# A change to a kernel

A Trainium2 kernel in Tile. Each change is traced through the code before it is run; then its result is given, and at the end why.

## The inputs

From the reference program:

~~~python
D_MODEL = 2048
BATCH = 1
SEQ = 256
DEPTH = 2
CHUNK = 64
Q_BLOCK = 128
EPS = 1e-6
CONV_WIDTH = 4
ML_HEADS = 4
ML_DV = D_MODEL // ML_HEADS
ML_DK = ML_DV // 2
ML_WIDTH = ML_HEADS * ML_DV
SSM_HEAD_DIM = 64
SSM_WIDTH = D_MODEL
SSM_HEADS = SSM_WIDTH // SSM_HEAD_DIM
SSM_GROUPS = 4
SSM_STATE = 128
SSM_CONV_CH = SSM_WIDTH + 2 * SSM_GROUPS * SSM_STATE
ATT_HEADS = D_MODEL // 128
ATT_HEAD_DIM = 128
ATT_WIDTH = ATT_HEADS * ATT_HEAD_DIM
KV_RANK = 512
IDX_HEADS = 16
IDX_DIM = 64
TOPK_MAX = 256
REL_BUCKETS = 32
REL_MAX_DIST = 128
GDN_QK_HEADS = D_MODEL // 128
GDN_V_HEADS = 2 * GDN_QK_HEADS
GDN_HEAD_DIM = 128
GDN_QK_WIDTH = GDN_QK_HEADS * GDN_HEAD_DIM
GDN_V_WIDTH = GDN_V_HEADS * GDN_HEAD_DIM
GDN_CONV_CH = 2 * GDN_QK_WIDTH + GDN_V_WIDTH
SPLIT_AB = (ML_HEADS * ML_DK, ML_HEADS * ML_DK, ML_WIDTH, ML_WIDTH, ML_WIDTH, ML_HEADS, ML_HEADS,
            SSM_WIDTH, SSM_CONV_CH, SSM_HEADS)
IN_AB = sum(SPLIT_AB)
OUT_AB = ML_WIDTH + SSM_WIDTH
~~~

The reference program's inputs, by name, type and shape:

~~~text
x: float32 [1, 256, 2048]
rel_bias: float32 [32, 16]
ab_norm: float32 [1, 2048]
ab_w_in: float32 [1, 2048, 13352]
ab_ml_b_i: float32 [1, 4]
ab_ml_b_f: float32 [1, 4]
ab_ml_norm: float32 [1, 2048]
ab_ssm_conv_w: float32 [1, 4, 3072]
ab_ssm_conv_b: float32 [1, 3072]
ab_ssm_dt_bias: float32 [1, 32]
ab_ssm_a_log: float32 [1, 32]
ab_ssm_d: float32 [1, 32]
ab_ssm_norm: float32 [1, 2048]
ab_w_out: float32 [1, 4096, 2048]
cd_norm: float32 [1, 2048]
cd_w_in: float32 [1, 2048, 18064]
cd_kv_norm: float32 [1, 512]
cd_w_uk: float32 [1, 512, 16, 128]
cd_w_uv: float32 [1, 512, 16, 128]
cd_gdn_conv_w: float32 [1, 4, 8192]
cd_gdn_dt_bias: float32 [1, 32]
cd_gdn_a_log: float32 [1, 32]
cd_gdn_norm: float32 [1, 128]
cd_w_out: float32 [1, 6144, 2048]
final_norm: float32 [2048]
~~~

## The kernel

This version passes the check below. Parts that the changes do not touch are left out, as marked.

~~~python
from contextlib import ExitStack
import concourse.bass as bass
import concourse.tile as tile
from concourse import mybir
from concourse.masks import make_identity
from concourse._compat import with_exitstack
F32 = mybir.dt.float32
F32R = mybir.dt.float32r
I32 = mybir.dt.int32
AF = mybir.ActivationFunctionType
OP = mybir.AluOpType
PSUM = bass.MemoryType.PSUM
DRAM = bass.MemoryType.DRAM
T = 256
D = 2048
EPS = 1e-6
AQ, AK, AV, AO, AZ, AI, AFG, AZB, AXBC, ADT = 0, 1024, 2048, 4096, 6144, 8192, 8196, 8200, 10248, 13320
# ... lines 18 to 22 left out
KG, WR, WS = 4, 3, 2
PAD, SHIFT = 64, {"h": (8, 24), "c": (32, 48), "u": (0, 0)}
# ... lines 25 to 31 left out
def rel_segments():
    def bucket(r):
        n = abs(r)
        b = n if n < REL_EXACT else REL_EXACT - 1 + sum(n >= f for f in LARGE_FROM)
        return b + (REL_HALF if r > 0 else 0)
    segs = []
    for i in range(383):
# ... lines 39 to 41 left out
        else:
            segs.append([i, i + 1, b])
    return segs
@with_exitstack
def trunk(ctx, tc, x, rel_bias, ab_norm, ab_w_in, ab_ml_b_i, ab_ml_b_f, ab_ml_norm, ab_ssm_conv_w,
# ... lines 47 to 50 left out
    V, A, G = nc.vector, nc.scalar, nc.gpsimd
    ticking = []
    class PE:
        @staticmethod
        def matmul(*args, **kw):
            return held(nc.tensor.matmul(*args, **kw))
        @staticmethod
        def transpose(*args, **kw):
            return held(nc.tensor.transpose(*args, **kw))
    def held(ins):
        return tc.keep_in_program_order(ins) if ticking else ins
    x, out = x[0], out[0]
    ab_w_in, ab_w_out, cd_w_in, cd_w_out = ab_w_in[0], ab_w_out[0], cd_w_in[0], cd_w_out[0]
    w_uk = cd_w_uk[0].rearrange("r h d -> r (h d)")
    w_uv = cd_w_uv[0].rearrange("r h d -> r (h d)")
    cp = ctx.enter_context(tc.tile_pool(name="cp", bufs=1))
    wp = ctx.enter_context(tc.tile_pool(name="wp", bufs=3))
    ps = ctx.enter_context(tc.tile_pool(name="ps", bufs=4, space=PSUM))
# ... lines 69 to 77 stand in the diff
    V.memset(tri, 1.0)
    G.affine_select(tri[:, 0:128], tri[:, 0:128], pattern=[[1, 128]], compare_op=OP.is_ge, fill=0.0, base=0, channel_multiplier=-1)
    ones = tri[:, 128:256]
    def mx(name):
        return ps.tile([128, 512], F32, name=name, tag="mx")
    def transpose(dst, src):
        PE.transpose(dst, src, ident[:src.shape[0], :src.shape[0]])
    def columns(name, vecs, pool=None, queue=nc.sync):
        n = sum(r for _, r in vecs)
        col = (pool or cp).tile([128, n], F32, name=name)
        done = 0
        while done < n:
            m = min(128, n - done)
            raw = wp.tile([128, 512], F32, name=name + "_raw", tag="cy", bufs=2)[:, 0:128]
            at = 0
            for v, r in vecs:
                lo, hi = max(at, done), min(at + r, done + m)
                if lo < hi:
                    queue.dma_start(raw[lo - done:hi - done], v[lo - at:hi - at])
                at += r
            pt = mx(name + "_ps")
            transpose(pt[:, :m], raw[:m])
            V.tensor_copy(col[:, done:done + m], pt[:, :m])
            done += m
# ... lines 102 to 110 stand in the diff
        q = wp.tile([128, 32], F32, name="nrq", tag="nrq", bufs=1)[:p, :n]
        V.tensor_scalar(v, src, scalar1=scale, scalar2=EPS, op0=OP.mult, op1=OP.add)
        V.tensor_scalar(q.bitcast(I32), v.bitcast(I32), scalar1=1, scalar2=None, op0=OP.logical_shift_right)
        V.tensor_scalar(dst.bitcast(I32), q.bitcast(I32), scalar1=-1, scalar2=0x5F3759DF, op0=OP.mult, op1=OP.add)
        for _ in range(3):
# ... lines 116 to 121 stand in the diff
            if next(gen, "end") == "end":
                bg.remove(gen)
    def drain(gen):
        for _ in gen:
            pass
        bg.remove(gen)
    steps = []
    scaling = {"gen": iter(()), "done": 8, "wait": None}
    def scaled_to(n):
        while scaling["done"] < n:
            next(scaling["gen"], None)
            scaling["done"] += 1
    def tick():
        if scaling["wait"] is not None and scaling["done"] < 8:
            scaling["wait"] -= 1
            if scaling["wait"] <= 0:
                scaled_to(scaling["done"] + 1)
                scaling["wait"] = 2
        ticking.append(True)
        if steps and next(steps[0], "end") == "end":
            steps.pop(0)
        ticking.clear()
    def lag(n):
        for _ in range(n):
            yield
    def flush():
        while steps:
# ... lines 149 to 181 stand in the diff
            w = load_w(src, r0 + g * 128, KG, [(c0, n, 0)], n, shift)
            if g + KG == nk:
                order = [(k, t) for t in range(2) for k in range(KG)]
# ... lines 185 to 195 stand in the diff
        pts = [ps.tile([128, 512], F32, name=f"pf{b}", tag="pt") for b in range((nb + 1) // 2)]
# ... lines 197 to 206 stand in the diff
                    scaled_to(i // 2 + 1)
                bs = slice(b * 128, b * 128 + 128)
                pt = pts[b // 2][:, b % 2 * 256:b % 2 * 256 + 256]
                PE.matmul(pt, wh[:, k, bs], xt[:, i, 0:256], start=g + k == 0 and b % 2 == 0, stop=False)
                PE.matmul(pt, wh[:, k, bs], xt[:, i, 256:512], start=False, stop=False)
                PE.matmul(pt, wl[:, k, bs], xt[:, i, 0:256], start=False, stop=last and k == m - 1 and (b % 2 == 1 or b == nb - 1))
                if at % nb == nb - 1:
                    tick()
        return pts
    def to_unit(pt, unit, k0, nk, gains):
        src = pt[:, :nk * 256].rearrange("p (k t) -> p k t", k=nk)
        if gains is None or len(gains) == 1:
            hi, lo = unit[:, k0:k0 + nk, 0:256], unit[:, k0:k0 + nk, 256:512]
            if gains is None:
                A.copy(hi, src)
                V.tensor_tensor(lo, src, hi.bitcast(F32), op=OP.subtract)
            else:
                A.activation(hi, src, AF.Copy, scale=gains[0])
                V.scalar_tensor_tensor(lo, src, gains[0], hi.bitcast(F32), op0=OP.mult, op1=OP.subtract)
        else:
            for i in range(nk):
                hi, lo = unit[:, k0 + i, 0:256], unit[:, k0 + i, 256:512]
                A.activation(hi, src[:, i], AF.Copy, scale=gains[i])
                V.scalar_tensor_tensor(lo, src[:, i], gains[i], hi.bitcast(F32), op0=OP.mult, op1=OP.subtract)
    def turning(y, unit, k0, nk, gains):
        for i in range(0, nk, 2):
            pt = mx("turn")
            for j in range(2):
                for t in range(2):
                    transpose(pt[:, j * 256 + t * 128:j * 256 + t * 128 + 128], y[:, t, (i + j) * 128:(i + j) * 128 + 128])
            g = gains if gains is None or len(gains) == 1 else gains[i:i + 2]
            to_unit(pt, unit, k0 + i, 2, g)
            yield
# ... lines 240 to 246 stand in the diff
        dg = pool.tile([128, 2, 128], F32, name="dg", tag="dg")
        rb = pool.tile([128, 256], F32, name="rb", tag="rb")
        xg = [pool.tile([128, 8, 256], F32, name=f"xg{i}", tag=tag) for i, tag in enumerate(("Dt", "KD"))]
        def split(i):
            both, part = slice(i * 2, i * 2 + 2), xg[i // 4][:, i % 4 * 2:i % 4 * 2 + 2]
            A.copy(hT[:, both, 0:256], part)
            V.tensor_tensor(hT[:, both, 256:512], part, hT[:, both, 0:256].bitcast(F32), op=OP.subtract)
        def turned(i):
            pt = mx("xt")
            for j in range(2):
                k = i * 2 + j
                for t in range(2):
                    transpose(pt[:, j * 256 + t * 128:j * 256 + t * 128 + 128], xr[:, t, k * 128:k * 128 + 128])
                src, dst, g = pt[:, j * 256:j * 256 + 256], xg[k // 8][:, k % 8], gain[:, k:k + 1]
                if j == 0:
                    A.activation(dst, src, AF.Copy, scale=g)
                else:
                    V.tensor_scalar(dst, src, scalar1=g, scalar2=None, op0=OP.mult)
            split(i)
        def squares(c):
            xc = xr[:, :, c * 512:c * 512 + 512]
            junk = wp.tile([128, 512], F32, name="junk", tag="cy", bufs=2)
            A.activation(junk, xc[:, 0], AF.Square, accum_out=ss[:, 0, c:c + 1])
            junk2 = wp.tile([128, 512], F32, name="junk2", tag="cy", bufs=2)
            V.scalar_tensor_tensor(junk2, xc[:, 1], 1.0, xc[:, 1], op0=OP.mult, op1=OP.mult, accum_out=ss[:, 1, c:c + 1])
        def root():
            V.tensor_reduce(s1, ss, axis=mybir.AxisListType.X, op=OP.add)
            rsqrt(rs, s1, 1.0 / D)
            for t in range(2):
                V.tensor_scalar(dg[:, t], ident, scalar1=rs[:, t:t + 1], scalar2=None, op0=OP.mult)
        def factor():
            yield from lag(at)
            rbp = mx("rbp")
            for t in range(2):
                PE.matmul(rbp[:, t * 128:t * 128 + 128], ones, dg[:, t], start=True, stop=True)
            A.copy(rb, rbp[:, 0:256])
        def rescaled():
            for i in range(8):
                both = xg[i // 4][:, i % 4 * 2:i % 4 * 2 + 2]
                V.tensor_tensor(both, both, rb.unsqueeze(1).to_broadcast([128, 2, 256]), op=OP.mult)
# ... lines 287 to 321 stand in the diff
        q = pool.tile([128, n], F32, name="l1q", tag=tag + "q")[:p]
        A.activation(e, z, AF.Abs)
        A.activation(e, e, AF.Exp, scale=-1.0)
        V.tensor_scalar(q, e, scalar1=2.0, scalar2=None, op0=OP.add)
        V.reciprocal(q, q)
        V.tensor_tensor(e, e, q, op=OP.mult)
        V.tensor_tensor(q, e, e, op=OP.mult)
        V.tensor_scalar(dst, q, scalar1=1.0 / 17, scalar2=None, op0=OP.mult)
        for c in (15, 13, 11, 9, 7, 5, 3):
# ... lines 331 to 370 stand in the diff
        V.tensor_scalar(gcol[:, G_ML:G_ML + 16], gcol[:, G_ML:G_ML + 16], scalar1=0.25, scalar2=None, op0=OP.mult)
        V.tensor_scalar(gcol[:, G_SSM:G_SSM + 16], gcol[:, G_SSM:G_SSM + 16], scalar1=0.5, scalar2=None, op0=OP.mult)
        V.tensor_scalar(gcol[:, G_GDN:G_GDN + 1], gcol[:, G_GDN:G_GDN + 1], scalar1=0.5, scalar2=None, op0=OP.mult)
        xconv = taps[0]
        bi = mp.tile([4, 1], F32, name="bi")
        nc.sync.dma_start(bi, ab_ml_b_i.rearrange("a n -> n a"))
        gbias, nea = [mp.tile([128, 36], F32, name=n) for n in ("gbias", "neab")]
# ... lines 378 to 384 stand in the diff
        RT = mp.tile([128, 2, 128], F32, name="RT")
        R2T = mp.tile([128, 2, 128], F32, name="R2T")
        enm = mp.tile([128, 2, 4], F32, name="enm")
# ... lines 388 to 396 stand in the diff
        bytok = lambda r: r.rearrange("p (t c) -> p t c", t=2)
        V.tensor_scalar(R[0:4], R[0:4], scalar1=bi, scalar2=None, op0=OP.add)
        za, lg = [gt.tile([128, 72], F32, name=n) for n in ("za", "lg")]
        V.tensor_tensor(bytok(za), bytok(pt[:, 0:128])[:, :, 28:64], gbias.unsqueeze(1).to_broadcast([128, 2, 36]), op=OP.add)
        V.tensor_scalar(bytok(za)[:, :, 0:4], bytok(za)[:, :, 0:4], scalar1=-1.0, scalar2=None, op0=OP.mult)
        log1p_exp_neg_abs(lg, za, gt, "ab")
        V.tensor_scalar(za, za, scalar1=0.0, scalar2=0.5, op0=OP.max, op1=OP.mult)
        V.tensor_tensor(za, za, lg, op=OP.add)
        V.tensor_scalar(RT[:, :, 32:64], bytok(za)[:, :, 4:36], scalar1=2.0, scalar2=None, op0=OP.mult)
        V.tensor_tensor(RT[:, :, 64:100], bytok(za), nea.unsqueeze(1).to_broadcast([128, 2, 36]), op=OP.mult)
        cums = mx("cums")
        for r0, c0, n in ((0, 64, 4), (32, 68, 32)):
            PE.matmul(cums[r0:r0 + n, 0:256], RT[:, 0, c0:c0 + n], tri, start=True, stop=False)
            PE.matmul(cums[r0:r0 + n, 128:256], RT[:, 1, c0:c0 + n], tri[:, 0:128], start=False, stop=True)
        R2 = gt.tile([128, 256], F32, name="R2")
        V.memset(R2, 0.0)
        V.tensor_tensor(R2[0:4], R[0:4], cums[0:4, 0:256], op=OP.subtract)
# ... lines 414 to 425 left out
        V.tensor_tensor(brow, cums[0:4, 0:256], crow, op=OP.add)
# ... lines 427 to 431 left out
        pt = mx("R2Tp")
        for t in range(2):
            transpose(pt[:, t * 128:t * 128 + 128], R2[:, t * 128:t * 128 + 128])
        V.tensor_copy(R2T, pt[:, 0:256].rearrange("p (t c) -> p t c", t=2))
        V.tensor_scalar(enm, R2T[:, :, 64:68], scalar1=-1.0, scalar2=88.0, op0=OP.mult, op1=OP.min)
# ... lines 437 to 446 stand in the diff
            def decays(g):
                cbm = sp.tile([128, 2, 128], F32, name="cbm", tag="cbm")
                cbo = sp.tile([128, 128], F32, name="cbo", tag="cbo", bufs=2)
                f = sp.tile([128, 2, 8], F32, name="f", tag="f", bufs=2)
                pt = mx("cbp")
                PE.matmul(pt[:, 0:256], BC[:, g, 0:128], BC[:, 4 + g], start=True, stop=True)
                PE.matmul(pt[:, 256:384], BC[:, g, 128:256], BC[:, 4 + g, 128:256], start=True, stop=True)
# ... lines 454 to 459 left out
                A.activation(cbo, pt[:, 128:256], AF.Copy, scale=0.25)
                heads8 = slice(32 + g * 8, 40 + g * 8)
                V.tensor_tensor(f[:, 0], Ab[:, :, 127], R2T[:, 0, heads8], op=OP.subtract)
                V.tensor_tensor(f[:, 1], R2T[:, 1, heads8], Ab[:, :, 127], op=OP.subtract)
                V.tensor_scalar(f, f, scalar1=0.0, scalar2=None, op0=OP.min)
                A.activation(f, f, AF.Exp)
                V.tensor_tensor(f[:, 0], f[:, 0], RT[:, 0, heads8], op=OP.mult)
                for h in range(8):
                    for c in range(2):
                        ab = Ab[:, h, c * 128:c * 128 + 128]
                        V.tensor_scalar(ab, ab, scalar1=R2T[:, c, 32 + g * 8 + h:33 + g * 8 + h], scalar2=0.0, op0=OP.subtract, op1=OP.min)
                    if h % 4 == 3:
                        A.activation(Ab[:, h - 3:h + 1], Ab[:, h - 3:h + 1], AF.Exp)
# ... lines 473 to 479 left out
            def heads(g, xf, zb, gated):
                xs = sp.tile([128, 2, 512], F32, name="xs", tag="xs")
# ... lines 482 to 516 left out
                ss = sp.tile([128, 2], F32, name="sss", tag="sss")
                rs = sp.tile([128, 2], F32, name="srs", tag="srs")
# ... lines 519 to 524 left out
                if g % 2 == 0:
                    units_b.append(yp.tile([128, 8, 512], F32R, name=f"ub{g // 2}", tag="u"))
# ... lines 527 to 530 left out
            for g in range(4):
# ... lines 532 to 534 left out
                for b in range(2):
                    xf.append(sp.tile([128, 512], F32, name="xf", tag="xf", bufs=2))
# ... lines 537 to 548 left out
        with tc.tile_pool(name="lp", bufs=1) as lp:
            ended = []
            def memory(h, qk, now):
                E = lp.tile([128, 384], F32, name="E", tag="E")
# ... lines 553 to 556 left out
                kq = mx("kq")
# ... lines 558 to 581 left out
                ss = lp.tile([128, 2], F32, name="lss", tag="lss", bufs=2)
                for t in range(2):
# ... lines 584 to 589 left out
                    junk = lp.tile([128, 512], F32, name="ljunk", tag="ljunk")
# ... lines 591 to 593 left out
                rs = lp.tile([128, 2], F32, name="lrs", tag="lrs", bufs=2)
# ... lines 595 to 607 left out
                if h % 2 == 0:
                    units_a.append(yp.tile([128, 8, 512], F32R, name=f"ua{h // 2}", tag="u"))
# ... lines 610 to 613 left out
            rb = mp.tile([32, 16], F32, name="rb")
# ... lines 615 to 625 left out
            for h in range(4):
                pts = proj_feat(ab_w_in, 0, X, [(AQ + h * 256, 256, 0), (AK + h * 256, 256, 256)])
                qk = lp.tile([128, 4, 256], F32, name="qk", tag="qk", bufs=2)
                for b in range(2):
                    A.copy(qk[:, b * 2:b * 2 + 2].rearrange("p b t -> p (b t)"), pts[b])
                now = {}
                steps.append(memory(h, qk, now))
                pts = proj_tok(ab_w_in, 0, X, AV + h * 512)
                v = lp.tile([128, 2, 512], F32, name="v", tag="v", bufs=2)
                A.copy(v[:, 0], pts[0])
                V.tensor_copy(v[:, 1], pts[1])
                now["v"] = v
                pts = proj_tok(ab_w_in, 0, X, AO + h * 512)
# ... lines 639 to 641 left out
                for t in range(2):
                    A.activation(og[:, t], pts[t], AF.Tanh, scale=0.5)
                now["o"] = og
                pts = proj_tok(ab_w_in, 0, X, AZ + h * 512)
# ... lines 646 to 656 left out
            gconv = columns("gconv", [(rows(cd_gdn_conv_w[0, i]), 64) for i in range(4)])
# ... lines 658 to 660 left out
    if stop == "ab":
        nc.sync.dma_start(out.rearrange("(t p) d -> p t d", p=128), xr)
        return
    with ExitStack() as st:
# ... lines 665 to 671 stand in the diff
        Dd = dp.tile([128, 32, 256], F32, name="Dd")
        KDd = dp.tile([32, 2, 128, 128], F32, name="KDd")
        Wd = dp.tile([128, 64, 64], F32, name="Wd")
# ... lines 675 to 679 left out
        iqT = kq.tile([128, 8, 256], F32, name="iqT")
        for i in range(2):
            pts = proj_feat(cd_w_in, 0, X, [(CIQ + i * 512, 512, 0)], raw=i == 0)
            for b in range(2):
                dst = iqT[:, i * 4 + b * 2:i * 4 + b * 2 + 2]
                if i == 0:
                    V.tensor_tensor(dst, pair(pts[b]), rb.unsqueeze(1).to_broadcast([128, 2, 256]), op=OP.mult)
                else:
                    A.copy(dst, pair(pts[b]))
            flush()
        dtb, nea = [kq.tile([128, 32], F32, name=n) for n in ("dtb", "nea")]
        for dst, src in ((dtb, cd_gdn_dt_bias), (nea, cd_gdn_a_log)):
            nc.sync.dma_start(dst, bass.AP(tensor=src.tensor, offset=src.offset, ap=[[0, 128], [1, 32]]))
        A.activation(nea, nea, AF.Exp)
        V.tensor_scalar(nea, nea, scalar1=-2.0, scalar2=None, op0=OP.mult)
        pts = proj_feat(cd_w_in, 0, X, [(CB, 64, 0), (CIW, 16, 64), (CIK, 64, 128), (CIK, 64, 192)])
        ikT = kq.tile([128, 2, 256], F32, name="ikT")
        G.memset(ikT, 0.0)
# ... lines 698 to 703 left out
        sc = kq.tile([128, 384], F32, name="sc")
# ... lines 705 to 760 left out
        def top():
# ... lines 762 to 765 left out
            for c0, n in ((0, 128), (128, 256)):
                cs = slice(c0, c0 + n)
                for i in range(8):
                    src = sc if i == 0 else work
# ... lines 770 to 782 left out
        def pairs(i, kc):
# ... lines 784 to 793 left out
            k0 = kq.tile([128, 4, 128], F32, name="k0", tag="k0", bufs=2)
            KD = kq.tile([128, 8, 256], F32, name="KD", tag="KD")
            junk = kq.tile([128, 128], F32, name="kjunk", tag="kjunk")
            for j in range(4):
# ... lines 798 to 804 left out
                for c in range(2):
                    cs = slice(c * 128, c * 128 + 128)
# ... lines 807 to 824 left out
        pts = proj_tok(cd_w_in, 0, X, CKV)
# ... lines 826 to 831 left out
        V.tensor_scalar(nrk, rk, scalar1=-1.0, scalar2=None, op0=OP.mult)
# ... lines 833 to 835 left out
        pt = mx("rkp")
# ... lines 837 to 843 left out
        at = ExitStack()
        tp = at.enter_context(tc.tile_pool(name="tp", bufs=1))
        sv = ExitStack()
        sp = sv.enter_context(tc.tile_pool(name="sv", bufs=1))
# ... lines 848 to 931 left out
        def new_unit():
            units.append(yp.tile([128, 8, 512], F32R, name=f"uc{len(units)}", tag="u"))
        def out_unit(u, then=None, cols=range(4)):
            out_proj(cd_w_out, u * 1024, units[u], then, cols)
        attended = []
        for g in range(4):
# ... lines 938 to 953 left out
            def attend(g, qd, kd, vd, zc):
# ... lines 955 to 979 left out
                def turned(h):
                    pp = mx("pp")
                    for b in range(3):
                        transpose(pp[:, b * 128:b * 128 + 128], L[h][:, b * 128:b * 128 + 128])
                    L[h] = ap.tile([128, 384], F32, name="PT", tag="PT", bufs=2)
                    A.copy(L[h], pp[:, 0:384])
                def values(h):
                    hs, b, at = slice(h * 128, h * 128 + 128), h // 2, h % 2 * 256
# ... lines 988 to 1011 left out
        with tc.tile_pool(name="gp", bufs=1) as gp:
# ... lines 1013 to 1025 left out
            for i in range(4):
# ... lines 1027 to 1047 left out
                for s in range(2):
# ... lines 1049 to 1051 left out
                    k0 = gp.tile([128, 2, 128], F32, name="k0g", tag="k0g", bufs=2)
# ... lines 1053 to 1062 left out
                    def scores(s, h0, kT, QD, Wt):
                        pq = mx("pq")
                        for j in range(2):
                            for c in range(2):
                                cs = slice(c * 128, c * 128 + 128)
# ... lines 1068 to 1087 left out
                    for b in range(2):
                        vf.append(gp.tile([128, 512], F32, name="vf", tag="vf", bufs=2))
# ... lines 1090 to 1092 left out
                    def delta(s, h0, qc, kT, k0, QD, Wt, vf, o, z, rq, rq2):
# ... lines 1094 to 1107 left out
                        for c in range(2):
                            cs = slice(c * 128, c * 128 + 128)
# ... lines 1110 to 1133 left out
                            if c == 0:
# ... lines 1135 to 1138 left out
                                pS = mx("pS")
                                for j in range(2):
                                    js = slice(j * 256, j * 256 + 256)
                                    PE.matmul(pS[:, js], k0[:, j], u[:, js], start=True, stop=True)
# ... lines 1143 to 1145 left out
                            else:
                                V.tensor_tensor(o[:, 1], po, o[:, 1], op=OP.add)
                        sso = gp.tile([128, 8], F32, name="sso", tag="sso", bufs=2)
                        for c in range(2):
                            for h in range(4):
                                A.activation(v[:, c, hsl[h]], o[:, c, hsl[h]], AF.Square, accum_out=sso[:, c * 4 + h:c * 4 + h + 1])
                        dup = lambda r: r.rearrange("p (c j) -> p c j", c=2)[:, :, s * 2:s * 2 + 2].unsqueeze(3).to_broadcast([128, 2, 2, 2])
# ... lines 1153 to 1155 left out
                        rsqrt(ys, sso, 1.0 / 128)
# ... lines 1157 to 1163 left out
                        yield from turning(o, units[-1], s * 4, 4, [gcol[:, G_GDN:G_GDN + 1]])
                    flush()
                    steps.append(delta(s, h0, qc, kT, k0, QD, Wt, vf, o, z, rq, rq2))
                    if i <= 2:
                        out_unit(i + 1, cols=(0, 1) if s == 0 else (2, 3))
            flush()
# ... lines 1170 to 1205 stand in the diff
        'cd_gdn_a_log', 'cd_gdn_norm', 'cd_w_out', 'final_norm']
_OUTS = [((1, 256, 2048), 'float32')]
def kernel(**inputs):
    import numpy as _np
# ... lines 1210 to 1215 left out
    for name in _INS:
        a = _np.ascontiguousarray(inputs[name])
        arrays[f"in_{name}_dram"] = a
        args.append(nc.dram_tensor(f"in_{name}_dram", a.shape, _mybir.dt.from_np(a.dtype), kind="ExternalInput").ap())
    for i, (shape, dtype) in enumerate(_OUTS):
        dt = _mybir.dt.from_np(_np.dtype(dtype))
        args.append(nc.dram_tensor(f"out_{i}_dram", shape, dt, kind="ExternalOutput").ap())
# ... lines 1223 to 1227 left out
~~~

## The check

Each version is built for the chip and then run in the instruction-level simulator with its race detector on. The run must end, and the outputs must be finite and agree with the reference within bounds. A version can fail by a data race, a semaphore race, a deadlock, NaN or inf, wrong values, a read of memory that it has not written, or a refusal by the build. The simulator fills memory that was never written with NaN and refuses most reads of bytes that still belong to an earlier tile. Tile gives a tile its slot at its first write; tiles of one tag take their slots in the order in which the code first writes them, while other ready work may be reordered; a deadlock over slots is found when the kernel is built. The race detector takes semaphore waits and drains, with what follows from them, as order. Queue order serves between TensorE's matmuls and transposes, except in the row-tile case below; on another engine it does not order a compute instruction's write after an earlier compute instruction's read, whatever the distance. It also counts as data races, when nothing orders them, two engines on one PSUM bank and 32-partition quadrant, reads included; two matmuls from different row tiles of one tiling mode into one bank and quadrant; and two Pool instructions in which different Q7 cores both read or both write the same 16 partitions, the cores being counted from each operand's start partition. A wait on an engine's compute instruction covers its earlier compute instructions. Most reads of SBUF or PSUM bytes last written under another tensor's name are refused, padding included.

## Change 1, to the kernel above

~~~diff
--- before.py
+++ after.py
@@ -69,9 +69,12 @@
     dp = ctx.enter_context(tc.tile_pool(name="dp", bufs=1, space=DRAM))
     xr = cp.tile([128, 2, D], F32, name="xr")
     gab_raw = cp.tile([16, 128], F32, name="gab_raw")
+    X_PARTS = [[(0, 1024), (1024, 2048)], [(0, 1024), (1024, 1536), (1536, 2048)]]
+    for t in range(2):
+        for a, b in X_PARTS[t]:
+            nc.sync.dma_start(xr[:, t, a:b], x[t * 128:t * 128 + 128, a:b])
     nc.scalar.dma_start(gab_raw, ab_norm[0].rearrange("(b p) -> b p", p=128))
-    for c in range(4):
-        (nc.scalar if c else nc.sync).dma_start(xr[:, :, c * 512:c * 512 + 512], x[:, c * 512:c * 512 + 512].rearrange("(t p) d -> p t d", p=128))
+    pin = tc.keep_in_program_order
     ident = cp.tile([128, 128], F32, name="ident")
     make_identity(nc, ident)
     tri = cp.tile([128, 256], F32, name="tri")
@@ -102,9 +105,6 @@
         return col
     rows = lambda ap: ap.rearrange("(b p) -> b p", p=128)
     gab = cp.tile([128, 16], F32, name="gab")
-    gab_ps = mx("gab_ps")
-    transpose(gab_ps[:, 0:16], gab_raw)
-    V.tensor_copy(gab, gab_ps[:, 0:16])
     def rsqrt(dst, src, scale):
         p, n = src.shape
         v = wp.tile([128, 32], F32, name="nrv", tag="nrv", bufs=1)[:p, :n]
@@ -116,6 +116,29 @@
             V.tensor_tensor(q, dst, dst, op=OP.mult)
             V.scalar_tensor_tensor(q, q, -0.5, v, op0=OP.mult, op1=OP.mult)
             V.scalar_tensor_tensor(dst, q, 1.5, dst, op0=OP.add, op1=OP.mult)
+    quarters = cp.tile([128, 3], F32, name="quarters")
+    for i in range(3):
+        V.memset(quarters[:, i:i + 1], 0.25 ** i / D)
+    def row_roots(pool, pin=lambda ins: ins):
+        s1 = pool.tile([128, 2], F32, name="rrs", tag="rrs")
+        v0 = pool.tile([128, 2, 3], F32, name="rrv0", tag="rrv0")
+        v = pool.tile([128, 2, 3], F32, name="rrv", tag="rrv")
+        q = pool.tile([128, 2], F32, name="rrq", tag="rrq")
+        y = pool.tile([128, 2], F32, name="rry", tag="rry")
+        def before_last(t, sums):
+            pin(V.tensor_reduce(s1[:, t:t + 1], sums, axis=mybir.AxisListType.X, op=OP.add))
+            pin(V.tensor_scalar(s1[:, t:t + 1], s1[:, t:t + 1], scalar1=EPS * D, scalar2=None, op0=OP.add))
+            pin(V.tensor_scalar(v0[:, t], quarters, scalar1=s1[:, t:t + 1], scalar2=None, op0=OP.mult))
+        def root(t, last):
+            yt, qt = y[:, t:t + 1], q[:, t:t + 1]
+            pin(V.scalar_tensor_tensor(v[:, t], quarters, last, v0[:, t], op0=OP.mult, op1=OP.add))
+            pin(V.tensor_scalar(qt.bitcast(I32), v[:, t, 0:1].bitcast(I32), scalar1=1, scalar2=None, op0=OP.logical_shift_right))
+            pin(V.tensor_scalar(yt.bitcast(I32), qt.bitcast(I32), scalar1=-1, scalar2=0x5F3759DF, op0=OP.mult, op1=OP.add))
+            for i in range(3):
+                pin(V.tensor_scalar(qt, yt, scalar1=yt, scalar2=v[:, t, i:i + 1], op0=OP.mult, op1=OP.mult))
+                pin(V.scalar_tensor_tensor(yt, qt, -3.0, yt, op0=OP.add, op1=OP.mult))
+            return yt
+        return before_last, root
     bg = []
     def pump():
         for gen in list(bg):
@@ -149,33 +172,40 @@
             tick()
     def load_w(src, r0, nk, pieces, n, shift):
         pump()
-        shaped = lambda w: w.rearrange("p (k n) -> p k n", n=n)
-        wr = shaped(wp.tile([128, KG * 512], F32, name="wr", tag="wr", bufs=WR))
-        if sum(m for _, m, _ in pieces) < n:
-            G.memset(wr[:, 0:nk, 0:n], 0.0)
-        for c0, m, at in pieces:
-            nc.sync.dma_start(wr[:, 0:nk, at:at + m], src[r0:r0 + nk * 128, c0:c0 + m].rearrange("(k p) n -> p k n", p=128))
-        wh = shaped(wp.tile([128, KG * 512 + PAD], F32R, name="wh", tag="wh", bufs=WS)[:, shift:shift + KG * 512])
-        wl = shaped(wp.tile([128, KG * 512 + PAD], F32R, name="wl", tag="wl", bufs=WS)[:, shift:shift + KG * 512])
+        wr = raw_w(src, r0, nk, pieces, n)
+        wh, wl = parts_w(n, shift)
         with tc.high_priority():
             A.copy(wh[:, 0:nk, 0:n], wr[:, 0:nk, 0:n])
             V.tensor_tensor(wl[:, 0:nk, 0:n], wr[:, 0:nk, 0:n], wh[:, 0:nk, 0:n].bitcast(F32), op=OP.subtract)
         return wh, wl
-    def proj_tok(src, r0, X, c0, n=512, apart=False):
-        pts = [ps.tile([128, 512], F32, name=f"pt{t}", tag="pt") for t in range(2)]
+    def raw_w(src, r0, nk, pieces, n, parts=None):
+        wr = wp.tile([128, KG * 512], F32, name="wr", tag="wr", bufs=WR).rearrange("p (k n) -> p k n", n=n)
+        if sum(m for _, m, _ in pieces) < n:
+            G.memset(wr[:, 0:nk, 0:n], 0.0)
+        k = 0
+        for m in parts or [nk]:
+            for c0, nc_, at in pieces:
+                nc.sync.dma_start(wr[:, k:k + m, at:at + nc_], src[r0 + k * 128:r0 + (k + m) * 128, c0:c0 + nc_].rearrange("(k p) n -> p k n", p=128))
+            k += m
+        return wr
+    def parts_w(n, shift):
+        return [wp.tile([128, KG * 512 + PAD], F32R, name=name, tag=name, bufs=WS)[:, shift:shift + KG * 512].rearrange("p (k n) -> p k n", n=n)
+                for name in ("wh", "wl")]
+    def proj_tok(src, r0, X, c0, n=512, apart=()):
+        pts = [ps.tile([128, 512], F32, name=f"pt{i}", tag="pt") for i in range(len(apart) or 2)]
         nk = len(X)
         shift = SHIFT[X[0][0].name[0]][0]
-        def part(w, k, t):
+        def part(pt, w, k, t, cs):
             (wh, wl), (xt, i) = w, X[k]
             hi, lo = xt[:, i, t * 128:t * 128 + 128], xt[:, i, 256 + t * 128:384 + t * 128]
-            PE.matmul(pts[t][:, :n], hi, wh[:, k % KG, :n], start=k == 0, stop=False)
-            PE.matmul(pts[t][:, :n], hi, wl[:, k % KG, :n], start=False, stop=False)
-            PE.matmul(pts[t][:, :n], lo, wh[:, k % KG, :n], start=False, stop=k == nk - 1)
+            PE.matmul(pt[:, cs], hi, wh[:, k % KG, cs], start=k == 0, stop=False)
+            PE.matmul(pt[:, cs], hi, wl[:, k % KG, cs], start=False, stop=False)
+            PE.matmul(pt[:, cs], lo, wh[:, k % KG, cs], start=False, stop=k == nk - 1)
         if apart:
             w = [load_w(src, r0 + g * 128, KG, [(c0, n, 0)], n, shift) for g in range(0, nk, KG)]
-            for t in range(2):
+            for pt, (t, cs) in zip(pts, apart):
                 for k in range(nk):
-                    part(w[k // KG], k, t)
+                    part(pt, w[k // KG], k, t, cs)
                     tick()
             return pts
         for g in range(0, nk, KG):
@@ -185,11 +215,11 @@
             else:
                 order = [(k, t) for k in range(KG) for t in range(2)]
             for i, (k, t) in enumerate(order):
-                part(w, g + k, t)
+                part(pts[t], w, g + k, t, slice(0, n))
                 if i % 2:
                     tick()
         return pts
-    def proj_feat(src, r0, X, pieces, groups=None, raw=False):
+    def proj_feat(src, r0, X, pieces, loads=None, raw=False):
         n = max(p[2] + p[1] for p in pieces)
         n = (n + 127) // 128 * 128
         nb = n // 128
@@ -197,10 +227,10 @@
         nk = len(X)
         shift = SHIFT[X[0][0].name[0]][1]
         kg = KG * 512 // n
-        for g, m in groups or [(g, min(kg, nk - g)) for g in range(0, nk, kg)]:
-            wh, wl = load_w(src, r0 + g * 128, m, pieces, n, shift)
+        for g, m in [(g, min(kg, nk - g)) for g in range(0, nk, kg)]:
+            wh, wl = loads[g // kg] if loads else load_w(src, r0 + g * 128, m, pieces, n, shift)
             last = g + m == nk
-            order = [(k, b) for b in range(nb) for k in range(m)] if last else [(k, b) for k in range(m) for b in range(nb)]
+            order = [(k, b) for b in range(nb) for k in range(m)] if last and not loads else [(k, b) for k in range(m) for b in range(nb)]
             for at, (k, b) in enumerate(order):
                 xt, i = X[g + k]
                 if xt is hT and not raw:
@@ -240,7 +270,7 @@
     def turn(*args):
         for _ in turning(*args):
             pass
-    def normed(gain, pool, first, at):
+    def normed(gain, pool, at):
         ss = pool.tile([128, 2, 4], F32, name="ss", tag="ss")
         s1 = pool.tile([128, 2], F32, name="s1", tag="s1")
         rs = pool.tile([128, 2], F32, name="rs", tag="rs")
@@ -287,35 +317,106 @@
                 split(i)
                 yield
         with tc.high_priority():
-            if first:
-                for i in range(8):
-                    turned(i)
-            else:
-                for c in range(4):
-                    squares(c)
-                    if c:
-                        turned(c * 2 - 2)
-                        turned(c * 2 - 1)
-                root()
-                turned(6)
-                turned(7)
-        if first:
             for c in range(4):
                 squares(c)
+                if c:
+                    turned(c * 2 - 2)
+                    turned(c * 2 - 1)
             root()
+            turned(6)
+            turned(7)
         steps.append(factor())
         scaling.update(gen=rescaled(), done=0, wait=None)
         return [(hT, k) for k in range(16)], rb
+    def first_normed(pool, loads, cols, n, shift):
+        ss = pool.tile([128, 2, 4], F32, name="ss", tag="ss")
+        xs = pool.tile([128, 2, D], F32, name="xs0", tag="xs0")
+        before_last, root = row_roots(pool, pin)
+        raw = [raw_w(ab_w_in, 0, 4, cols, n, (1, 1, 2)), raw_w(ab_w_in, 512, 4, cols, n, (2, 2)), raw_w(ab_w_in, 1024, 4, cols, n)]
+        def square(E, t, a, b, i):
+            junk = wp.tile([128, 512], F32, name="junk", tag="cy", bufs=2)[:, 0:b - a]
+            src, to = xr[:, t, a:b], ss[:, t, i:i + 1]
+            if E is A:
+                pin(A.activation(junk, src, AF.Square, accum_out=to))
+            else:
+                pin(V.scalar_tensor_tensor(junk, src, 1.0, src, op0=OP.mult, op1=OP.mult, accum_out=to))
+        def scaled(i, ts=(0, 1)):
+            cs = slice(i * 256, i * 256 + 256)
+            if 0 in ts:
+                pin(A.activation(xs[:, 0, cs], xr[:, 0, cs], AF.Copy, scale=y[0]))
+            if 1 in ts:
+                pin(V.tensor_scalar(xs[:, 1, cs], xr[:, 1, cs], scalar1=y[1], scalar2=None, op0=OP.mult))
+        pts = {}
+        def turned(i):
+            pt = pts[i] = mx("xt")
+            for j in range(2):
+                for t in range(2):
+                    k = i * 2 + j
+                    transpose(pt[:, j * 256 + t * 128:j * 256 + t * 128 + 128], xs[:, t, k * 128:k * 128 + 128])
+        def split(i):
+            for j in range(2):
+                k = i * 2 + j
+                src, hi, lo, g = pts[i][:, j * 256:j * 256 + 256], hT[:, k, 0:256], hT[:, k, 256:512], gab[:, k:k + 1]
+                pin(A.activation(hi, src, AF.Copy, scale=g))
+                pin(V.scalar_tensor_tensor(lo, src, g, hi.bitcast(F32), op0=OP.mult, op1=OP.subtract))
+        def part(g, k0, k1, E=(A, V)):
+            if len(loads) == g:
+                loads.append(parts_w(n, shift))
+            wh, wl = loads[g]
+            ks = slice(k0, k1)
+            if A in E:
+                pin(A.copy(wh[:, ks], raw[g][:, ks]))
+            if V in E:
+                pin(V.tensor_tensor(wl[:, ks], raw[g][:, ks], wh[:, ks].bitcast(F32), op=OP.subtract))
+        y = []
+        for c in range(4):
+            square(V if c % 2 else A, 0, c * 512, c * 512 + 512, c)
+            if c == 2:
+                before_last(0, ss[:, 0, 0:3])
+        y.append(root(0, ss[:, 0, 3:4]))
+        gab_ps = mx("gab_ps")
+        transpose(gab_ps[:, 0:16], gab_raw)
+        for c in range(3):
+            square(A, 1, c * 512, c * 512 + 512, c)
+        pin(V.tensor_scalar(gab, gab_ps[:, 0:16], scalar1=-0.125, scalar2=None, op0=OP.mult))
+        scaled(0, (0,))
+        before_last(1, ss[:, 1, 0:3])
+        square(V, 1, 1536, 2048, 3)
+        part(0, 0, 1, (A,))
+        y.append(root(1, ss[:, 1, 3:4]))
+        scaled(0, (1,))
+        turned(0)
+        scaled(1, (0,))
+        part(0, 0, 1, (V,))
+        scaled(1, (1,))
+        split(0)
+        turned(1)
+        part(0, 1, 2)
+        yield
+        scaled(2)
+        split(1)
+        for i in range(1, 8):
+            if i == 2:
+                raw.append(raw_w(ab_w_in, 1536, 4, cols, n))
+            part(i // 2, i % 2 * 2, i % 2 * 2 + 2)
+            if i < 7:
+                turned(i + 1)
+                if i < 6:
+                    scaled(i + 2)
+                split(i + 1)
+            yield
+            yield
     pair = lambda pt: pt.rearrange("p (k t) -> p k t", k=2)
     def out_proj(w, r0, unit, then=None, cols=range(4)):
         X = [(unit, k) for k in range(8)]
         for c in cols:
-            pts = proj_tok(w, r0, X, c * 512, apart=then is not None and c == 3)
-            for t in range(2):
-                xc = xr[:, t, c * 512:c * 512 + 512]
-                V.tensor_tensor(xc, pts[t], xc, op=OP.add)
+            apart = then[1] if then and c == 3 else ()
+            pts = proj_tok(w, r0, X, c * 512, apart=apart)
+            for pt, (t, cs) in zip(pts, apart or ((0, slice(0, 512)), (1, slice(0, 512)))):
+                xc = xr[:, t, c * 512 + cs.start:c * 512 + cs.stop]
+                V.tensor_tensor(xc, pt[:, cs], xc, op=OP.add)
                 if then:
-                    then(c, t)
+                    then[0](c, t, cs)
     def log1p_exp_neg_abs(dst, z, pool, tag):
         p, n = z.shape
         e = pool.tile([128, n], F32, name="l1e", tag=tag + "e")[:p]
@@ -331,40 +432,45 @@
             V.scalar_tensor_tensor(dst, dst, 1.0 / c, q, op0=OP.add, op1=OP.mult)
         V.scalar_tensor_tensor(dst, dst, 1.0, e, op0=OP.add, op1=OP.mult)
     def conv_gate(pt, taps, b, nb, bias, dst):
-        y = wp.tile([128, 512], F32, name="cy", tag="cy", bufs=2)
-        for i in range(2):
-            u, yi = pt[:, i * 256:i * 256 + 256], y[:, i * 256:i * 256 + 256]
-            tap = lambda k: taps[:, k * nb + b + i:k * nb + b + i + 1]
-            if bias is None:
-                A.activation(yi, u, AF.Copy, scale=tap(3))
-            else:
-                A.activation(yi, u, AF.Identity, scale=tap(3), bias=bias[:, b + i:b + i + 1])
-            for s in (1, 2, 3):
-                V.scalar_tensor_tensor(yi[:, s:256], u[:, 0:256 - s], tap(3 - s), yi[:, s:256], op0=OP.mult, op1=OP.add)
-        A.activation(dst, y, AF.Tanh, scale=0.5)
-        V.scalar_tensor_tensor(dst, dst, 1.0, y, op0=OP.add, op1=OP.mult)
+        with tc.high_priority():
+            y = wp.tile([128, 512], F32, name="cy", tag="cy", bufs=2)
+            for i in range(2):
+                u, yi = pt[:, i * 256:i * 256 + 256], y[:, i * 256:i * 256 + 256]
+                tap = lambda k: taps[:, k * nb + b + i:k * nb + b + i + 1]
+                if bias is None:
+                    A.activation(yi, u, AF.Copy, scale=tap(3))
+                else:
+                    A.activation(yi, u, AF.Identity, scale=tap(3), bias=bias[:, b + i:b + i + 1])
+                for s in (1, 2, 3):
+                    V.scalar_tensor_tensor(yi[:, s:256], u[:, 0:256 - s], tap(3 - s), yi[:, s:256], op0=OP.mult, op1=OP.add)
+            A.activation(dst, y, AF.Tanh, scale=0.5)
+            V.scalar_tensor_tensor(dst, dst, 1.0, y, op0=OP.add, op1=OP.mult)
     def gate2(dst, pt):
-        A.activation(dst, pt, AF.Tanh, scale=0.5)
-        V.scalar_tensor_tensor(dst, dst, 1.0, pt, op0=OP.add, op1=OP.mult)
+        with tc.high_priority():
+            A.activation(dst, pt, AF.Tanh, scale=0.5)
+            V.scalar_tensor_tensor(dst, dst, 1.0, pt, op0=OP.add, op1=OP.mult)
     yp = ctx.enter_context(tc.tile_pool(name="yp", bufs=2))
     hT = cp.tile([128, 16, 512], F32R, name="hT")
     with ExitStack() as st:
         mp = st.enter_context(tc.tile_pool(name="mp", bufs=1))
         np1 = ExitStack()
-        X, rb = normed(gab, np1.enter_context(tc.tile_pool(name="np1", bufs=1)), True, 9)
-        rb2 = rb.unsqueeze(1).to_broadcast([128, 2, 256])
+        X = [(hT, k) for k in range(16)]
+        first_w = []
+        beginning = first_normed(np1.enter_context(tc.tile_pool(name="np1", bufs=1)), first_w, [(AXBC + 2048, 512, 0)], 512, SHIFT["h"][1])
+        next(beginning)
+        steps.append(beginning)
         BC = mp.tile([128, 8, 256], F32, name="BC")
         taps = []
         def bc_half(i):
-            pts = proj_feat(ab_w_in, 0, X, [(AXBC + 2048 + i * 512, 512, 0)], None if i else [(0, 1), (1, 1), (2, 2), (4, 4), (8, 4), (12, 4)], raw=True)
+            pts = proj_feat(ab_w_in, 0, X, [(AXBC + 2048 + i * 512, 512, 0)], None if i else first_w)
             if not taps:
                 taps.append(columns("xconv", [(rows(ab_ssm_conv_w[0, k]), 24) for k in range(4)] + [(rows(ab_ssm_conv_b[0]), 24)], mp))
             xconv = taps[0]
             for b in range(2):
-                V.tensor_tensor(pair(pts[b]), pair(pts[b]), rb2, op=OP.mult)
                 conv_gate(pts[b], xconv, 16 + i * 4 + b * 2, 24, xconv[:, 96:120], BC[:, i * 4 + b * 2:i * 4 + b * 2 + 2].rearrange("p b t -> p (b t)"))
         bc_half(0)
         flush()
+        np1.close()
         gcol = columns("gcol", [(rows(ab_ml_norm[0]), 16), (rows(ab_ssm_norm[0]), 16),
                                 (rows(cd_norm[0]), 16), (rows(cd_kv_norm[0]), 4), (rows(cd_gdn_norm[0]), 1)])
         G_ML, G_SSM, G_CD, G_KV, G_GDN = 0, 16, 32, 48, 52
@@ -378,7 +484,7 @@
         V.memset(nea, -2.0)
         for dst, src, at, n in ((gbias, ab_ml_b_f, 0, 4), (gbias, ab_ssm_dt_bias, 4, 32), (nea, ab_ssm_a_log, 4, 32)):
             nc.sync.dma_start(dst[:, at:at + n], bass.AP(tensor=src.tensor, offset=src.offset, ap=[[0, 128], [1, n]]))
-        A.activation(nea[:, 4:36], nea[:, 4:36], AF.Exp)
+        pin(A.activation(nea[:, 4:36], nea[:, 4:36], AF.Exp))
         V.tensor_scalar(nea[:, 4:36], nea[:, 4:36], scalar1=-2.0, scalar2=None, op0=OP.mult)
         dskip = mp.tile([128, 32], F32, name="dskip")
         nc.sync.dma_start(dskip, bass.AP(tensor=ab_ssm_d.tensor, offset=ab_ssm_d.offset, ap=[[0, 128], [1, 32]]))
@@ -388,9 +494,9 @@
         cb = mp.tile([128, 4, 256], F32, name="cb")
         tmps = ExitStack()
         gt = tmps.enter_context(tc.tile_pool(name="gt", bufs=1))
-        pts = proj_feat(ab_w_in, 0, X, [(AI, 4, 0), (AFG, 4, 28), (ADT, 32, 32)], raw=True)
+        pts = proj_feat(ab_w_in, 0, X, [(AI, 4, 0), (AFG, 4, 28), (ADT, 32, 32)])
         R = gt.tile([64, 256], F32, name="R")
-        V.tensor_tensor(R, pts[0][0:64, 0:256], rb[0:64], op=OP.mult)
+        A.copy(R, pts[0][0:64, 0:256])
         pt = mx("RTp")
         for t in range(2):
             transpose(pt[:, t * 64:t * 64 + 64], R[:, t * 128:t * 128 + 128])
@@ -437,10 +543,7 @@
         A.activation(enm, enm, AF.Exp)
         nc.sync.dma_start(cb, bass.AP(tensor=cd_.tensor, offset=cd_.offset, ap=[[0, 128], [256, 4], [1, 256]]))
         tmps.close()
-        scaling["wait"] = 4
         bc_half(1)
-        scaled_to(8)
-        np1.close()
         with tc.tile_pool(name="sp", bufs=1) as sp:
             units_b = []
             Ms = {}
@@ -665,7 +768,7 @@
         qp = st.enter_context(tc.tile_pool(name="qp", bufs=1))
         kp = ExitStack()
         kq = kp.enter_context(tc.tile_pool(name="kq", bufs=1))
-        X, rb = normed(gcol[:, G_CD:G_CD + 16], kq, False, 6)
+        X, rb = normed(gcol[:, G_CD:G_CD + 16], kq, 6)
         scaling["wait"] = 9
         kTd = dp.tile([16, 128, 256], F32, name="kTd")
         k0d = dp.tile([128, 16, 128], F32, name="k0d")
@@ -1170,36 +1273,50 @@
         with tc.tile_pool(name="fp", bufs=1) as fp:
             gb = fp.tile([128, D], F32, name="gb", tag="gb")
             nc.sync.dma_start(gb, bass.AP(tensor=final_norm.tensor, offset=final_norm.offset, ap=[[0, 128], [1, D]]))
-            ss = fp.tile([128, 2, 4], F32, name="fss")
-            s1 = fp.tile([128, 2], F32, name="fs1")
-            rs = fp.tile([128, 2], F32, name="frs")
-            def scaled(t, d, E):
-                cs = slice(d * 512, d * 512 + 512)
-                if E is A:
-                    A.activation(xr[:, t, cs], xr[:, t, cs], AF.Copy, scale=rs[:, t:t + 1])
-                else:
-                    V.tensor_scalar(xr[:, t, cs], xr[:, t, cs], scalar1=rs[:, t:t + 1], scalar2=None, op0=OP.mult)
-                nc.sync.dma_start(out[t * 128:t * 128 + 128, cs], xr[:, t, cs])
-            def gained(c, t):
-                xc = xr[:, t, c * 512:c * 512 + 512]
-                jk = fp.tile([128, 512], F32, name="fjunk", tag="fjunk", bufs=2)
-                squared = A.activation(jk, xc, AF.Square, accum_out=ss[:, t, c:c + 1])
-                (V if t and c < 3 else G).tensor_tensor(xc, xc, gb[:, c * 512:c * 512 + 512], op=OP.mult)
-                if c < 3:
+            A.activation(gb, gb, AF.Copy, scale=-0.125)
+            ss = fp.tile([128, 2, 5], F32, name="fss")
+            before_last, root = row_roots(fp)
+            def gained(c, t, cs):
+                at = slice(c * 512 + cs.start, c * 512 + cs.stop)
+                xc, n = xr[:, t, at], cs.stop - cs.start
+                jk = fp.tile([128, 512], F32, name="fjunk", tag="fjunk", bufs=2)[:, 0:n]
+                i = c + (cs.start > 0)
+                if c < 3 or cs.stop < 512:
+                    A.activation(jk, xc, AF.Square, accum_out=ss[:, t, i:i + 1])
+                    (V if t and c < 3 else G).tensor_tensor(xc, xc, gb[:, at], op=OP.mult)
+                    if i == 2 + t:
+                        before_last(t, ss[:, t, 0:i + 1])
                     return
                 if t:
-                    with tc.issue_after(squared.ins):
-                        for d in range(1, 4):
-                            scaled(0, d, A)
-                V.tensor_reduce(s1[:, t:t + 1], ss[:, t], axis=mybir.AxisListType.X, op=OP.add)
-                rsqrt(rs[:, t:t + 1], s1[:, t:t + 1], 1.0 / D)
+                    V.scalar_tensor_tensor(jk, xc, 1.0, xc, op0=OP.mult, op1=OP.mult, accum_out=ss[:, t, i:i + 1])
+                else:
+                    A.activation(jk, xc, AF.Square, accum_out=ss[:, t, i:i + 1])
+                    G.tensor_tensor(xc, xc, gb[:, at], op=OP.mult)
+                yt = root(t, ss[:, t, i:i + 1])
+                rows = slice(t * 128, t * 128 + 128)
+                def by_v(a, b):
+                    V.tensor_scalar(xr[:, t, a:b], xr[:, t, a:b], scalar1=yt, scalar2=None, op0=OP.mult)
+                def by_a(a, b):
+                    A.activation(xr[:, t, a:b], xr[:, t, a:b], AF.Copy, scale=yt)
+                def store(queue, a, b):
+                    queue.dma_start(out[rows, a:b], xr[:, t, a:b])
                 if t:
-                    for d in range(4):
-                        scaled(1, d, A if d % 2 else V)
+                    by_v(0, 512)
+                    store(nc.sync, 0, 512)
+                    by_a(512, 1024)
+                    store(nc.scalar, 512, 1024)
+                    by_v(1024, 1536)
+                    by_a(1536, at.start)
+                    store(nc.sync, 1024, 1536)
+                    V.scalar_tensor_tensor(xc, xc, yt, gb[:, at], op0=OP.mult, op1=OP.mult)
+                    store(nc.sync, 1536, 2048)
                 else:
-                    scaled(0, 0, A)
+                    for d in range(0, 2048, 1024):
+                        by_a(d, d + 512)
+                        by_a(d + 512, d + 1024)
+                        store(nc.sync, d, d + 1024)
             out_unit(4)
-            out_unit(5, gained)
+            out_unit(5, (gained, ((0, slice(0, 512)), (1, slice(0, 256)), (1, slice(256, 512)))))
 _INS = ['x', 'rel_bias', 'ab_norm', 'ab_w_in', 'ab_ml_b_i', 'ab_ml_b_f', 'ab_ml_norm', 'ab_ssm_conv_w',
         'ab_ssm_conv_b', 'ab_ssm_dt_bias', 'ab_ssm_a_log', 'ab_ssm_d', 'ab_ssm_norm', 'ab_w_out',
         'cd_norm', 'cd_w_in', 'cd_kv_norm', 'cd_w_uk', 'cd_w_uv', 'cd_gdn_conv_w', 'cd_gdn_dt_bias',
~~~

### Trace

1. The hunks, in order.
 - Load of `x`: five DMAs on `nc.sync` into `xr`; `pin` names `tc.keep_in_program_order`.
 - The early transpose of `gab_raw` and fill of `gab` go away.
 - New `quarters` [128,3] in `cp`, and `row_roots` with tags rrs, rrv0, rrv, rrq, rry.
 - `load_w` is cut into `raw_w` (tag wr, 3 slots) and `parts_w` (tags wh, wl, 2 slots each). `proj_tok` takes `apart` as a list, so up to three "pt" tiles.
 - `proj_feat` takes `loads`; `normed` loses `first`; new generator `first_normed` (tags xs0, ss, cy, mx).
 - `out_proj` takes `then` as a pair; `conv_gate` and `gate2` run at high priority.
 - The setup uses `first_normed`; the `rb` multiplications go; `np1` closes earlier.
 - The final norm uses `row_roots`, ss [128,2,5], and `gb` scaled by -0.125.

2. Load of `x`. Row half 0 covers 0-1024 and 1024-2048; half 1 covers 0-1024, 1024-1536, 1536-2048. All of `xr` is written under its own name before any `square` reads it. Closed.

3. Does `row_roots` give the right root? `before_last` makes s1 = partial sum + EPS*D and v0[i] = 0.25^i/D * s1. `root` adds quarters*last, so v[i] = 0.25^i * (mean + EPS).
 The first guess is the usual integer trick. With r the Newton iterate, one step of `(q-3)*y` is -2 times the Newton result.
 Trip 0: q = y²v, y = -2·r1. Trip 1: q = 4·r1²·v/4 = r1²v, y = (q-3)(-2·r1) = 4·r2. Trip 2: q = 16·r2²·v/16, y = -8·r3.
 The factor -8 must meet -1/8: `gab` is taken with `scalar1=-0.125`, and `gb` with `scale=-0.125`. Both callers cancel it.
 Operands: `scalar1=yt, scalar2=v[:, t, i:i + 1]` are two fp32 [P,1] scalars; the Trainium skill on VectorE asks that two pointer scalars share a dtype, and they do.

4. Writers of `ss` in `first_normed`. Half 0: columns 0 and 2 by A, 1 and 3 by V; `before_last(0, ss[:, 0, 0:3])` comes at c == 2, when 0, 1, 2 are traced; `root(0, ss[:, 0, 3:4])` follows c = 3. Half 1: columns 0-2 by A, `before_last(1, …)`, then V writes column 3, then `root(1, …)`. No column is read unwritten.

5. Could the pinned streams block each other over "cy", two slots? The junk order is A, V, A, V, A, A, A, V, over two slots. A's second square of half 1 may wait for V's half-0 column 3, which needs only `before_last(0)`, itself waiting on A's earlier squares. V's last junk may wait for A's half-1 c=1. Every wait points to an earlier line, so pinning to program order adds no cycle.

6. Does every matmul of `bc_half(0)` find its operands already traced? `proj_feat` has nb = 4, kg = 4, and with `loads` the order is k-major, so there is one tick per k.
 Before k=0: `split(0)` has written hT 0,1; weight parts 0 and 1 are cut; `loads` holds one entry, so `if loads` is true.
 Tick 1 (after k=0): `scaled(2)`, `split(1)` writes hT 2,3; i=1: `part(0, 2, 4)`, `turned(2)`, `scaled(3)`, `split(2)`. k=2 and 3 are served.
 Tick 3 (after k=2), i=2: `raw_w(… 1536 …)`, `part(1, 0, 2)` appends loads[1], `split(3)` gives hT 6,7. At g=4, `loads[1]` exists.
 Tick 7 (after k=6), i=4: `part(2, 0, 2)` appends loads[2]; k=8 finds it, with hT 8,9 from `split(4)` at tick 5.
 Tick 11 (after k=10), i=6: `part(3, 0, 2)`, `split(7)` gives hT 14,15. Tick 13 (after k=12), i=7: `part(3, 2, 4)`, before k=14.
 Tick 15 ends the generator and `steps` pops it. No index error and no read ahead of a write.

7. Slots in that loop. wr: three tiles at the start, the fourth at i=2 takes raw[0]'s slot, whose last readers are `part(0, 2, 4)` at i=1. wh/wl: loads[2] at tick 7 needs the matmuls of k 0-3, all traced; loads[3] at tick 11 needs k 4-7, traced. mx: gab_ps, xt0, xt1, xt2 fill four; xt3 takes gab_ps, read before by the `gab` line; xt4 needs `split(0)`, xt7 needs `split(3)`; all earlier. No cycle over slots.

8. Transposes and scaling: `turned(i)` always follows both halves of `scaled(i)`: 0 and 1 before the first yield, 2 at tick 1, `scaled(i + 2)` for 3 to 7. `raw_w` parts (1,1,2), (2,2) and [4] each cover four k, so no NaN in wr.

9. Is the k-major last group legal for accumulation? Two 256-column blocks share a bank; `start` falls only on k=0 with b even. The Trainium skill on PSUM says `first_mm` clears the whole bank's bits and later matmuls overwrite where bits are clear, so b=1 at k=0 overwrites and then adds. `stop` falls on the lo matmul of b=1 at the last k, the bank's last. Closed.

10. PSUM sharing in `split`: A reads pt into `hi`, then V reads pt and `hi.bitcast(F32)`. V needs `hi`, so the two reads of the bank are ordered. V has one PSUM tensor input, which the Trainium skill permits.

11. Is a multiplication by the row factor lost? hT now holds x·(-8r)·(-gain/8) = x·r·gain, so dropping `rb2` in `bc_half` and `rb[0:64]` for `R` is right; `scaling["done"]` is still 8, so `scaled_to` does nothing. The second `normed` call passes three arguments, matching. Old `rb` has no remaining printed use before `rb = mp.tile([32, 16]…`.

12. `np1.close()` follows `flush()`; xs0 is last read by `turned(7)`. np1 held two 8 KiB xg tiles plus dg and rb; now 16 KiB xs0 and small tiles, so space does not grow there.

13. `proj_tok` with three parts: three "pt" tiles of four slots; the third uses columns 256:512 of its own bank, with `start` at k == 0 per tile. `out_proj` reads `pt[:, cs]`, exactly what was written. Both weight groups fit two slots.

14. Final norm. Half 0: `i == 2 + t` hits at c=2, sums 0:3, then root with column 3. Half 1: hits at c=3, cs 0:256, sums 0:4; the last piece has i=4, `root(1, ss[:, 1, 4:5])`. Column 4 of half 0 is never read.
 Gains for half 1: 0-1536 by V, 1536-1792 by G, 1792-2048 in the last `scalar_tensor_tensor` with yt and gb. Half 0: all four blocks by G, then `by_a`. Each is gained once and scaled once; the stores cover 0-2048 in both halves. `rows` is rebound only locally in `gained`.

15. High priority in `conv_gate` and `gate2`: no yield inside the block; "cy" tiles still follow code order. The internals of `keep_in_program_order` are not printed; program order was shown feasible in steps 5 to 7.

16. Weighing: no fault found. The riskiest access is the read of `loads[g // kg]` and hT inside the ticking loop, closed by the trip count of step 6 (`part(i // 2, …)` and `split(i + 1)` come at least one k ahead). What remains is unseen scheduler behaviour around pinning. The forecast is that the version passes.

Verdict before the run: it passes the check (chance of passing: 87 in 100).

### Result

The version passed the check.

## Why change 1 passed

A near version read memory that it had not written, or went out of bounds:

~~~text
RuntimeError: Attempt to read data for sbuf tensor wh_392 (id: 39) accessed memory that's potentially conflicting with
  - wh_240 (line 192, id: 35)
~~~

From that version to this one:

~~~diff
--- before.py
+++ after.py
@@ -231,5 +231,5 @@
             wh, wl = loads[g // kg] if loads else load_w(src, r0 + g * 128, m, pieces, n, shift)
             last = g + m == nk
-            order = [(k, b) for b in range(nb) for k in range(m)] if last else [(k, b) for k in range(m) for b in range(nb)]
+            order = [(k, b) for b in range(nb) for k in range(m)] if last and not loads else [(k, b) for k in range(m) for b in range(nb)]
             for at, (k, b) in enumerate(order):
                 xt, i = X[g + k]
~~~

The change could most easily have broken in `bc_half(0)`, where the ticks inside `proj_feat` cut the weights that the same loop reads. Three groups of 16 steps give 12 ticks before g = 12. The generator cuts `part(3, 0, 2)` at tick 11 and `part(3, 2, 4)` only at tick 13; hT 14 and 15 are already written by `split(7)` at tick 11. With `if last and not loads` the last group stays k-major: tick 13 comes after k = 12, so k = 14 finds its weights written.

The near version lacks `and not loads`. Its last group runs b-major, so the first four steps are k = 12, 13, 14, 15 of b = 0, and the first tick of the group, tick 13, follows k = 15. The reads of k = 14 and 15 are therefore traced before their writes, and no dependency can make them wait. The message names `wh_392` against `wh_240`. With `WS` = 2 slots the fourth `wh` tile takes the second one's slot, so these are likely loads[3] and loads[1], the first bad read being k = 14 at b = 0. The deciding rule is the checker's: most reads of bytes last written under another tensor's name are refused, a matmul's read of its weights among them.

On a chip. No chip run of this version is shown, and a pass in the simulator leaves that open.

The trace in hindsight. The forecast was right. Step 6 decided it: it takes the order as k-major because `loads` is set and sets tick 13 before k = 14, which is the margin the near run loses. Step 7's sharing of a slot by every second `wh` tile fits the pair in the message.

One false step. Step 5: V's column 3 of half 0 "needs only `before_last(0)`". It also needs its part of `x` loaded and a junk slot that an earlier square frees; both are earlier, so no cycle follows. Step 10 is also short: it orders the reads of A and V within one j, but A's read for j = 1 needs nothing from V's read of the same bank for j = 0; what keeps those two apart is that Tile orders two engines on one bank of a tile.

Step 11 on `rb` and step 15 on `keep_in_program_order` rested on left-out code. The pass settles, for the simulator, the doubt about pinning.

To carry over. When a loop's own ticks produce the operands that it reads later, count the ticks against the loop order of every group, the last one above all: with a tick every nb steps, a block-major last group that has no more k than blocks, as here, reads all its k before its first tick.
